# A change to a kernel

A Trainium2 kernel in Tile. Each change is traced through the code before it is run; then its result is given, and at the end why.

## The inputs

From the reference program:

~~~python
D_MODEL = 1024
BATCH = 1
SEQ = 1024
DEPTH = 2
HEAD_DIM = 64
ROPE_THETA = 10000.0
EPS = 1e-6
N_MIXERS = 2
DIL_GROUPS = ((128, 1), (512, 4), (2048, 16))
N_DIL_GROUPS = len(DIL_GROUPS)
DIL_HEADS = D_MODEL // HEAD_DIM
DIL_WIDTH = DIL_HEADS * HEAD_DIM
DIL_IN = 3 * N_DIL_GROUPS * DIL_WIDTH + DIL_WIDTH
DIFF_HEADS = D_MODEL // HEAD_DIM // 2
DIFF_QK_DIM = HEAD_DIM
DIFF_V_DIM = 2 * HEAD_DIM
DIFF_WIDTH = DIFF_HEADS * DIFF_V_DIM
DIFF_QK_WIDTH = 2 * DIFF_HEADS * DIFF_QK_DIM
DIFF_IN = 2 * DIFF_QK_WIDTH + 2 * DIFF_WIDTH
Q_BLOCK = 128
N_DIL_LAYERS = (DEPTH + 1) // 2
N_DIFF_LAYERS = DEPTH // 2
kernel_name = "hybrid_dilated_diff_attention_trunk"
_drawn_inputs = setup_inputs
def setup_inputs(seed: int = 0) -> dict:
    key = jax.random.key(seed)
    ks = jax.random.split(key, 12)
    f32 = jnp.float32
    x = jax.random.normal(ks[0], (BATCH, SEQ, D_MODEL), f32)
    norm_pre = 1.0 + 0.05 * jax.random.normal(ks[1], (DEPTH, D_MODEL), f32)
    norm_post = 1.0 + 0.05 * jax.random.normal(ks[2], (DEPTH, D_MODEL), f32)
    dil_w_in = jax.random.normal(ks[3], (N_DIL_LAYERS, D_MODEL, DIL_IN), f32) * D_MODEL ** -0.5
    dil_w_out = jax.random.normal(ks[4], (N_DIL_LAYERS, DIL_WIDTH, D_MODEL), f32) * DIL_WIDTH ** -0.5
    diff_w_in = jax.random.normal(ks[5], (N_DIFF_LAYERS, D_MODEL, DIFF_IN), f32) * D_MODEL ** -0.5
    diff_w_out = jax.random.normal(ks[6], (N_DIFF_LAYERS, DIFF_WIDTH, D_MODEL), f32) * DIFF_WIDTH ** -0.5
    diff_lambda_q1 = 0.1 * jax.random.normal(ks[7], (N_DIFF_LAYERS, DIFF_QK_DIM), f32)
    diff_lambda_k1 = 0.1 * jax.random.normal(ks[8], (N_DIFF_LAYERS, DIFF_QK_DIM), f32)
    diff_lambda_q2 = 0.1 * jax.random.normal(ks[9], (N_DIFF_LAYERS, DIFF_QK_DIM), f32)
    diff_lambda_k2 = 0.1 * jax.random.normal(ks[10], (N_DIFF_LAYERS, DIFF_QK_DIM), f32)
    diff_subln = 1.0 + 0.05 * jax.random.normal(ks[11], (N_DIFF_LAYERS, DIFF_V_DIM), f32)
    return {"x": x, "norm_pre": norm_pre, "norm_post": norm_post,
            "dil_w_in": dil_w_in, "dil_w_out": dil_w_out,
            "diff_w_in": diff_w_in, "diff_w_out": diff_w_out,
            "diff_lambda_q1": diff_lambda_q1, "diff_lambda_k1": diff_lambda_k1,
            "diff_lambda_q2": diff_lambda_q2, "diff_lambda_k2": diff_lambda_k2,
            "diff_subln": diff_subln}
def setup_inputs(seed=0):
    import zlib
    import numpy as np
    out = dict(_drawn_inputs(seed))
    spreads = {}
    factors = {'diff_lambda_q2': 23.962,
     'diff_lambda_k2': 46.168,
     'diff_lambda_q1': 8.0,
     'diff_lambda_k1': 8.0}
    for name, (base, spread) in spreads.items():
        noise = np.random.default_rng([zlib.crc32(name.encode()), seed]).standard_normal(out[name].shape)
        drawn = base * np.exp(spread * noise) if base else spread * noise
        out[name] = __import__('jax').numpy.asarray(drawn.astype(out[name].dtype))
    for name, factor in factors.items():
        out[name] = (out[name] * factor).astype(out[name].dtype)
    return out
~~~

## The kernel

This version passes the check below.

~~~python
import math
from contextlib import ExitStack
import numpy as np
import concourse.bass as bass
import concourse.tile as tile
from concourse import mybir
from concourse._compat import with_exitstack
F32 = mybir.dt.float32
F32R = mybir.dt.float32r
AF = mybir.ActivationFunctionType
ALU = mybir.AluOpType
AX = mybir.AxisListType
PSUM = bass.MemoryType.PSUM
DRAM = bass.MemoryType.DRAM
P = 128
T = 1024
D = 1024
KT = D // P
NB = T // P
HD = 64
NG = 3
EPS = 1e-6
NEG = -1.0e30
QSCALE = HD ** -0.5
LAMBDA_INIT = 0.8 - 0.6 * math.exp(-0.3 * 1)
SQ_SHIFT = 2.0 ** -32
SQ_CLAMP = 2.0 ** 40
SQ_LIMIT = 2.0 ** 64
LN_LIMIT = 2.0 ** 62
LEAD0, RATE0 = 1.9, 2.2
LEAD1, RATE1 = 1.9, 1.2
def tables():
    tok = np.arange(T)
    expo = -np.arange(0, HD, 2, dtype=np.float32) / np.float32(HD)
    freqs = np.power(np.float32(10000.0), expo).astype(np.float32)
    ang = (tok.astype(np.float32)[None, :] * freqs[:, None]).astype(np.float32)
    cos, sin = np.cos(ang).astype(np.float32), np.sin(ang).astype(np.float32)
    sc = np.float32(QSCALE)
    cos = np.stack([cos * sc, cos * sc, cos, cos], axis=1).reshape(128, T)
    sin = np.stack([sin * sc, sin * sc, sin, sin], axis=1).reshape(128, T)
    def add(ok):
        return np.where(ok, 0.0, NEG).astype(np.float32)
    p = np.arange(128)
    prev = add(p[None, :] >= p[:, None])
    cur = add(p[None, :] <= p[:, None])
    pair = add((p[None, :] <= p[:, None]) & ((p[None, :] - p[:, None]) % 2 == 0))
    zero = np.zeros((128, 512), np.float32)
    return {
        "cos": np.ascontiguousarray(cos),
        "sin": np.ascontiguousarray(sin),
        "masks": np.ascontiguousarray(np.concatenate([prev, cur, pair], axis=1)),
        "maskd": np.ascontiguousarray(np.concatenate([zero, cur], axis=1)),
        "ident": np.eye(128, dtype=np.float32),
        "ones": np.ones((128, 128), np.float32),
    }
@with_exitstack
def trunk(ctx: ExitStack, tc: tile.TileContext, a: dict, out: bass.AP):
    nc = tc.nc
    ctx.enter_context(tc.manual_schedule(engines={mybir.EngineType.PE}))
    x_v = a["x"][0].rearrange("(n p) c -> n p c", p=P)
    out_v = out[0].rearrange("(n p) c -> n p c", p=P)
    dram = ctx.enter_context(tc.tile_pool(name="dram", bufs=1, space=DRAM))
    v0_d = dram.tile([NG, 16, NB, P, P], F32, name="v0_d")
    v1_d = dram.tile([8, NB, P, 2 * P], F32, name="v1_d")
    st_d = dram.tile([16, NG, 2, T], F32, name="st_d")
    wt_d = dram.tile([16, NG, T], F32, name="wt_d")
    y_d = [dram.tile([KT, P, T], F32, name=f"y_d{l}") for l in range(2)]
    sil_d = [dram.tile([KT, P, T], F32, name=f"sil_d{l}") for l in range(2)]
    qk_d = dram.tile([32, 4, 2, 32, T], F32, name="qk_d")
    h1_d = dram.tile([NB, P, D], F32, name="h1_d")
    keep = ctx.enter_context(tc.tile_pool(name="keep", bufs=1))
    wp = ctx.enter_context(tc.tile_pool(name="wp", bufs=3))
    ps = ctx.enter_context(tc.tile_pool(name="ps", bufs=2, space=PSUM))
    XH = keep.tile([P, KT, T], F32R, name="XH")
    XL = keep.tile([P, KT, T], F32R, name="XL")
    ident = keep.tile([P, P], F32, name="ident")
    nc.sync.dma_start(ident, a["ident"])
    def low(eng, o, full, hi):
        eng.tensor_tensor(o, full, hi.bitcast(F32), ALU.subtract)
    turn = [0]
    def alt():
        turn[0] += 1
        return nc.vector if turn[0] % 2 else nc.gpsimd
    def rstd(pool, ss, scale, tag):
        v = pool.tile([P, 1], F32, tag=tag + "v", name="v")
        r = pool.tile([P, 1], F32, tag=tag + "r", name="r")
        t = pool.tile([P, 1], F32, tag=tag + "t", name="t")
        nc.vector.tensor_scalar(v, ss, scale, EPS, ALU.mult, ALU.add)
        nc.scalar.activation(r, v, AF.Ln)
        nc.scalar.activation(r, r, AF.Exp, scale=-0.5)
        nc.vector.scalar_tensor_tensor(t, r, r, v, ALU.mult, ALU.mult)
        nc.vector.tensor_scalar(t, t, -0.5, 1.5, ALU.mult, ALU.add)
        nc.vector.tensor_mul(r, r, t)
        return r
    def normed(pool, rows, g_b):
        ss = pool.tile([P, 1], F32, tag="ss", name="ss")
        xn = pool.tile([P, D], F32, tag="xn", name="xn")
        nc.scalar.activation(xn, rows, AF.Square, accum_out=ss)
        r = rstd(pool, ss, 1.0 / D, "pre")
        nc.vector.scalar_tensor_tensor(xn, rows, r, g_b, ALU.mult, ALU.mult)
        return xn
    def to_xt(xn, n, tag):
        for c in range(2):
            pt = ps.tile([P, 512], F32, tag=tag, name="pt_x")
            for j in range(4):
                kt = 4 * c + j
                nc.tensor.transpose(
                    out=pt[:, ts(j)], in_=xn[:, ts(kt)], identity=ident
                )
            src = pt.rearrange("p (j q) -> p j q", j=4)
            hi = XH[:, 4 * c : 4 * c + 4, ts(n)]
            nc.scalar.copy(hi, src)
            low(nc.vector, XL[:, 4 * c : 4 * c + 4, ts(n)], src, hi)
    def exp_and_ln():
        tc.keep_in_program_order(nc.scalar.preload_act_table_set("natural_log_exp_and_others"))
    def ts(j, w=P):
        return slice(j * w, (j + 1) * w)
    def bcast_row(pool, src, tag):
        t = pool.tile([P, D], F32, tag=tag, name=tag, bufs=1)
        nc.sync.dma_start(t, src.partition_broadcast(P))
        return t
    def raw_tile(shape):
        return wp.tile(shape, F32, tag="raw", name="raw", bufs=2)
    def w_tiles(shape):
        return (
            wp.tile(shape, F32R, tag="wh", name="wh"),
            wp.tile(shape, F32R, tag="wl", name="wl"),
        )
    def split(wh, wl, raw):
        nc.scalar.copy(wh, raw)
        low(alt(), wl, raw, wh)
    def w_cols(w, c0, nc_):
        return w[:, c0 : c0 + nc_].rearrange("(k p) c -> p k c", p=P)
    def load_cols(w, c0):
        raw = raw_tile([P, KT, P])
        nc.sync.dma_start(raw, w_cols(w, c0, P))
        return raw
    def v_unit(w, c0, xh_, xl_, dst):
        parts = []
        for c in range(2):
            raw = raw_tile([P, 4, 256])
            nc.sync.dma_start(
                raw, w[4 * c * P : 4 * (c + 1) * P, c0 : c0 + 256].rearrange("(k p) c -> p k c", p=P)
            )
            wh, wl = w_tiles([P, 4, 256])
            split(wh, wl, raw)
            parts.append((wh, wl))
        for b2 in range(NB // 2):
            pv = ps.tile([P, 512], F32, tag="pj", name="pv")
            for e in range(2):
                o = pv[:, ts(e, 256)]
                k = 0
                for kt in range(KT):
                    wh, wl = (t[:, kt % 4, :] for t in parts[kt // 4])
                    xh, xl = xh_[:, kt, ts(2 * b2 + e)], xl_[:, kt, ts(2 * b2 + e)]
                    for l, r_ in ((xh, wh), (xh, wl), (xl, wh)):
                        nc.tensor.matmul(o, lhsT=l, rhs=r_, start=k == 0, stop=k == 3 * KT - 1)
                        k += 1
                        yield 256
            dst(b2, pv)
    written = set()
    def qk_unit(pool, unit, w, cq, ck, sub=1, on_pool=False):
        raws = [load_cols(w, cq), load_cols(w, ck)]
        tiles = []
        for half in range(2):
            wh, wl = w_tiles([P, KT, P])
            for s, raw in enumerate(raws):
                src = raw.rearrange("p k (h e f) -> p k h e f", h=2, e=2)[:, :, :, half, :]
                dh = wh.rearrange("p k (f s h) -> p k s h f", s=2, h=2)[:, :, s]
                dl = wl.rearrange("p k (f s h) -> p k s h f", s=2, h=2)[:, :, s]
                split(dh, dl, src)
            tiles.append((wh, wl))
        r = pool.tile([P, 2, T], F32, tag="r", name="r", bufs=1)
        for c in range(2):
            tok = ts(c, 512)
            pp = []
            for half in range(2):
                o = ps.tile([P, 512], F32, tag="pj", name="pqk")
                yield from project(o, *tiles[half], tok)
                pp.append(o)
            nat = (lambda t: t) if sub == 1 else (lambda t: t.rearrange("p (a r) -> p a r", r=sub))
            put = lambda t: t.rearrange("p (r c a) -> p c a r", r=sub, c=2)[:, c]
            if sub == 1:
                put = lambda t: t[:, tok]
            x, eng = pp, nc.vector
            if on_pool:
                x, eng = [pool.tile([P, 512], F32, tag="x", name="x") for _ in range(2)], nc.gpsimd
                for i in range(2):
                    nc.scalar.copy(x[i], pp[i])
            t1, t3, t2, t4 = (pool.tile([P, 512], F32, tag="t", name="t", bufs=3) for i in range(4))
            eng.tensor_mul(t1, x[0], cos[:, tok])
            eng.tensor_mul(t3, x[0], sin[:, tok])
            eng.tensor_mul(t2, x[1], sin[:, tok])
            nc.gpsimd.tensor_sub(put(r[:, 0, :]), nat(t1), nat(t2))
            eng.tensor_mul(t4, x[1], cos[:, tok])
            nc.gpsimd.tensor_add(put(r[:, 1, :]), nat(t4), nat(t3))
        written.add(unit)
        for e in range(2):
            nc.sync.dma_start(qk_d[unit, :, e].rearrange("s f t -> f s t"), r[:, e, :])
    def heads_in(pool, unit, h):
        stack = []
        for s in range(2):
            t = pool.tile([P, T], F32, tag="qs", name="qs")
            src = qk_d[unit, 2 * s + h].rearrange("e f t -> (e f) t")
            for i in range(2):
                nc.sync.dma_start(t[64 * i : 64 * i + 64], src)
            stack.append(t)
        qs, ks = stack
        qh, ql, ka = (pool.tile([P, T], F32R, tag=t, name=t) for t in ("qh", "ql", "ka"))
        nc.scalar.copy(qh, qs)
        nc.scalar.copy(ka, ks)
        low(nc.gpsimd, ql, qs, qh)
        low(nc.vector, ka[64:], ks[64:], ka[64:])
        return qh, ql, ka
    def project(o, wh, wl, tok):
        k = 0
        for kt in range(KT):
            for l, r_ in ((wh, XH), (wh, XL), (wl, XH)):
                nc.tensor.matmul(o, lhsT=l[:, kt, :], rhs=r_[:, kt, tok], start=k == 0, stop=k == 3 * KT - 1)
                k += 1
                yield 512
    def gate_unit(pool, layer, w, c0, f):
        raw = load_cols(w, c0)
        wh, wl = w_tiles([P, KT, P])
        split(wh, wl, raw)
        for c in range(2):
            o = ps.tile([P, 512], F32, tag="pj", name="pg")
            yield from project(o, wh, wl, ts(c, 512))
            s = pool.tile([P, 512], F32, tag="sil", name="sil")
            nc.scalar.activation(s, o, AF.Silu)
            nc.sync.dma_start(sil_d[layer][f, :, ts(c, 512)], s)
    def run(gen):
        for _ in gen:
            pass
    class Filler:
        def __init__(self, gen):
            self.gen, self.credit = gen, 0.0
        def __call__(self, cycles):
            self.credit += cycles
            while self.gen is not None and self.credit > 0:
                try:
                    cost = next(self.gen)
                except StopIteration:
                    self.gen = None
                    return
                if cost is None:
                    self.credit = 0.0
                    return
                self.credit -= cost
        def until(self, unit):
            while unit not in written:
                self.credit -= next(self.gen)
        def rest(self):
            if self.gen is not None:
                run(self.gen)
                self.gen = None
    stored = set()
    def put_y(layer, kt, c, y):
        tok = ts(c, 512)
        if kt == KT - 1:
            nc.scalar.copy(XH[:, kt, tok], y)
            low(nc.vector, XL[:, kt, tok], y, XH[:, kt, tok])
        else:
            nc.sync.dma_start(y_d[layer][kt, :, tok], y)
            if c:
                stored.add((layer, kt))
    def out_block(n, banks, kt, wh, wl):
        for k, (l, r_) in enumerate(((XH, wh), (XH, wl), (XL, wh))):
            for c in range(2):
                nc.tensor.matmul(
                    banks[c], lhsT=l[:, kt, ts(n)], rhs=r_[:, ts(c, 512)],
                    start=kt == 0 and k == 0, stop=kt == KT - 1 and k == 2,
                )
                yield 512
    def out_banks(n):
        return [ps.tile([P, 512], F32, tag=("pj", "s", "pt")[n % 3], name="po") for _ in range(2)]
    def out_weights(pool, w, kt):
        raw = raw_tile([P, D])
        nc.sync.dma_start(raw, w[ts(kt), :])
        if pool is None:
            wh, wl = w_tiles([P, D])
        else:
            wh, wl = (pool.tile([P, D], F32R, tag=f"{t}{kt}", name=t, bufs=1) for t in ("owh", "owl"))
        split(wh, wl, raw)
        return wh, wl
    def out_first(layer, w, banks):
        banks += out_banks(0)
        for kt in range(KT - 1):
            while (layer, kt) not in stored:
                yield None
            yr = raw_tile([P, T])
            nc.sync.dma_start(yr, y_d[layer][kt])
            split(XH[:, kt, :], XL[:, kt, :], yr)
            yield from out_block(0, banks, kt, *out_weights(None, w, kt))
    RESIDENT = 6
    def out_rest(pool, w, banks, finish):
        run(out_block(0, banks, KT - 1, *out_weights(None, w, KT - 1)))
        later, ws = [finish(0, *banks)], {}
        for blocks in ((1, 2), (3, 4), (5, 6), (7,)):
            banks = {n: out_banks(n) for n in blocks}
            for kt in range(KT):
                if kt < RESIDENT and kt not in ws:
                    ws[kt] = out_weights(pool, w, kt)
                wt = ws[kt] if kt in ws else out_weights(None, w, kt)
                for n in blocks:
                    run(out_block(n, banks[n], kt, *wt))
            ready, later = later, []
            for n in blocks:
                later.append(finish(n, *banks[n]))
            if blocks == (7,):
                return ready + later
            for f in ready:
                if f is not None:
                    f()
    def post_norm(pool, p0, p1, g_b, res):
        s2 = pool.tile([P, 2], F32, tag="s2", name="s2")
        ss = pool.tile([P, 1], F32, tag="pss", name="pss")
        t = pool.tile([P, D], F32, tag="pn", name="pn")
        for c, p_ in enumerate((p0, p1)):
            nc.scalar.activation(t[:, ts(c, 512)], p_, AF.Square, accum_out=s2[:, c : c + 1])
        nc.vector.tensor_add(ss, s2[:, 0:1], s2[:, 1:2])
        r = rstd(pool, ss, 1.0 / D, "post")
        for c, p_ in enumerate((p0, p1)):
            nc.vector.scalar_tensor_tensor(
                t[:, ts(c, 512)], p_, r, g_b[:, ts(c, 512)], ALU.mult, ALU.mult
            )
        nc.gpsimd.tensor_add(t, t, res)
        return t
    w0 = a["dil_w_in"][0]
    SUB = (1, 4, 8)
    def by_residue(t, sub):
        return t.rearrange("p (a r) -> p r a", r=sub)
    with tc.tile_pool(name="v0", bufs=3) as vp:
        XBH = vp.tile([P, KT, T], F32R, name="XBH", bufs=1)
        XBL = vp.tile([P, KT, T], F32R, name="XBL", bufs=1)
        def values0(g, quads):
            xh_, xl_ = (XH, XL) if g == 0 else (XBH, XBL)
            for qd in quads:
                def dst(b2, pv, qd=qd):
                    vs = vp.tile([P, 2, 4, 2, HD], F32R, tag="v", name="vs")
                    src = pv.rearrange("p (b h f) -> p (b h) f", b=2, h=4)
                    hi = vs.rearrange("p b h e f -> p (b h) e f")
                    nc.scalar.copy(hi[:, :, 0, :], src)
                    low(nc.vector, hi[:, :, 1, :], src, hi[:, :, 0, :])
                    for e in range(2):
                        nc.sync.dma_start(
                            v0_d[g, 4 * qd : 4 * qd + 4, 2 * b2 + e].rearrange("h k c -> k h c"),
                            vs[:, e].rearrange("p h e f -> p h (e f)").bitcast(F32),
                        )
                yield from v_unit(w0, 2 * NG * D + g * D + qd * 256, xh_, xl_, dst)
        def reorder(sub):
            for kt in range(KT):
                for i, (d_, s_) in enumerate(((XBH, XH), (XBL, XL))):
                    o = d_[:, kt, :].rearrange("p (r a) -> p r a", r=sub)
                    v = by_residue(s_[:, kt, :], sub).bitcast(F32)
                    if i == 0:
                        nc.scalar.copy(o, v)
                    else:
                        alt().tensor_copy(o, v)
        exp_and_ln()
        with tc.tile_pool(name="start", bufs=2) as sp:
            g_b = bcast_row(sp, a["norm_pre"][0], "g_b")
            v = values0(0, (0,))
            for n in range(NB):
                xb = sp.tile([P, D], F32, tag="xb", name="xb")
                nc.sync.dma_start(xb, x_v[n])
                to_xt(normed(sp, xb, g_b), n, "pt")
                if n >= 2 and n % 2 == 0:
                    for _ in range(48):
                        next(v)
            run(v)
        run(values0(0, (1,)))
        reorder(SUB[1])
        for f in range(4):
            run(gate_unit(vp, 0, w0, 3 * NG * D + f * P, f))
        run(values0(1, range(4)))
        reorder(SUB[2])
        for f in range(4, 8):
            run(gate_unit(vp, 0, w0, 3 * NG * D + f * P, f))
        run(values0(0, (2, 3)))
        run(values0(2, range(4)))
    cos = keep.tile([P, T], F32, name="cos")
    sin = keep.tile([P, T], F32, name="sin")
    nc.sync.dma_start(cos, a["cos"])
    nc.sync.dma_start(sin, a["sin"])
    exp_and_ln()
    with tc.tile_pool(name="l0", bufs=2) as lp:
        masks = lp.tile([P, 384], F32, tag="masks", name="masks", bufs=1)
        nc.sync.dma_start(masks, a["masks"])
        mask = [masks[:, 0:256], masks[:, 0:256], masks[:, 256:384]]
        class Head:
            def __init__(self, pr, g, h):
                self.pr, self.g, self.h = pr, g, h
                self.pb, self.pt, self.parts = {}, {}, {}
            def load(self):
                self.fin = heads_in(lp, NG * self.pr + self.g, self.h)
                self.vt = lp.tile([P, NB, P], F32R, tag="v", name="vt")
                nc.sync.dma_start(
                    self.vt.bitcast(F32), v0_d[self.g, 2 * self.pr + self.h].rearrange("b k c -> k b c"))
            def column(self, b):
                return 4 * (b % 2) + b // 2 if self.g == 1 else b
            def keys(self, b):
                alone = self.g == 2 or (b == 0 if self.g == 0 else b % 2 == 0)
                return (b, 1) if alone else (b - 1, 2)
            def scores(self, c):
                qh, ql, ka = self.fin
                st = self.st
                sc = ps.tile([P, 512], F32, tag="s", name="sc")
                pm = lp.tile([P, 512], F32, tag="pm", name="pm", bufs=4)
                nm = lp.tile([P, 2], F32, tag="nm", name="nm")
                cost = 0
                jobs = []
                for b in (2 * c, 2 * c + 1):
                    k0, nk = self.keys(b)
                    w_ = nk * P
                    cols = slice(256 * (b % 2), 256 * (b % 2) + w_)
                    kv = ka[:, k0 * P : k0 * P + w_]
                    for k, q in enumerate((qh, ql)):
                        nc.tensor.matmul(sc[:, cols], lhsT=q[:, ts(b)], rhs=kv, start=k == 0, stop=k == 1)
                        cost += 256
                    for i in range(nk):
                        self.pb[b, k0 + i] = pm[:, cols.start + i * P : cols.start + (i + 1) * P]
                    jobs.append((b % 2, cols, w_, self.column(b)))
                for e, cols, w_, j in jobs:
                    m = mask[self.g]
                    nc.vector.tensor_tensor_reduce(
                        pm[:, cols], sc[:, cols], m[:, m.shape[1] - w_ :], 1.0, -3.0e38,
                        ALU.add, ALU.max, st[:, 0, j : j + 1])
                    nc.vector.tensor_scalar_mul(nm[:, e : e + 1], st[:, 0, j : j + 1], -1.0)
                    nc.scalar.activation(
                        pm[:, cols], pm[:, cols], AF.Exp, bias=nm[:, e : e + 1],
                        accum_out=st[:, 1, j : j + 1])
                return cost
            def transposes(self, c):
                tp = ps.tile([P, 512], F32, tag="pt", name="tp")
                n = 0
                for kb in (2 * c, 2 * c + 1):
                    for b in (kb, kb + 1):
                        if (b, kb) in self.pb:
                            self.pt[kb, b] = n
                            nc.tensor.transpose(out=tp[:, ts(n)], in_=self.pb.pop((b, kb)), identity=ident)
                            n += 1
                w_ = n * P
                ph = lp.tile([P, 512], F32R, tag="ph", name="ph")
                pl = lp.tile([P, 512], F32R, tag="pl", name="pl")
                nc.scalar.copy(ph[:, :w_], tp[:, :w_])
                low(nc.vector, pl[:, :w_], tp[:, :w_], ph[:, :w_])
                self.parts[c] = (ph, pl)
                return 256 * n
            def product(self, c):
                cost = 0
                if c == 0:
                    self.up = [None, None]
                for kb in (2 * c, 2 * c + 1):
                    for half in range(2):
                        qs = [b for b in range(4 * half, 4 * half + 4) if (kb, b) in self.pt]
                        if not qs:
                            continue
                        first = self.up[half] is None
                        if first:
                            self.up[half] = ps.tile([P, 512], F32, tag="u", name="up")
                        at = self.pt[kb, qs[0]]
                        for src in self.parts[c]:
                            nc.tensor.matmul(
                                self.up[half][:, (qs[0] - 4 * half) * P : (qs[-1] + 1 - 4 * half) * P],
                                lhsT=self.vt[:, kb, :], rhs=src[:, at * P : (at + len(qs)) * P],
                                start=first, stop=False, skip_group_check=True)
                            first = False
                            cost += 256
                if c % 2:
                    self.store(c // 2)
                return cost
            def store(self, half):
                up, g = self.up[half], self.g
                ul = lp.tile([HD, 512], F32, tag="ul", name="ul", bufs=1)
                nc.scalar.copy(ul, up[HD:, :])
                uo = self.u[HD * self.h : HD * self.h + HD, :]
                n_ = SUB[g] // 2
                v = uo[:, ts(half, 512)] if g == 0 else by_residue(uo, SUB[g])[:, n_ * half : n_ * (half + 1), :]
                o3 = (lambda t: t) if g == 0 else (lambda t: t.rearrange("p (r a) -> p r a", r=n_))
                nc.vector.tensor_add(v, o3(up[:HD, :]), o3(ul))
        def put_stats(pr, g, st):
            if g == 0:
                tp = ps.tile([P, 512], F32, tag="pt", name="tps")
                nc.tensor.transpose(out=tp[:32, :P], in_=st.rearrange("p h e b -> p (h e b)"), identity=ident)
                sr = lp.tile([32, P], F32, tag="sr", name="sr")
                nc.vector.tensor_copy(sr, tp[:32, :P])
            for h in range(2):
                for e in range(2):
                    row = st_d[2 * pr + h, g, e]
                    if g == 0:
                        nc.sync.dma_start(
                            row.rearrange("(b q) -> b q", b=8), sr[16 * h + 8 * e : 16 * h + 8 * e + 8, :])
                    elif g == 1:
                        nc.sync.dma_start(
                            row.rearrange("(f q r) -> q f r", f=2, r=4),
                            st[:, h, e, :].rearrange("p (f r) -> p f r", f=2))
                    else:
                        nc.sync.dma_start(row.rearrange("(q r) -> q r", r=8), st[:, h, e, :])
        def joint(pr):
            s = lp.tile([P, NG, 2, 16], F32, tag="js", name="js")
            for h in range(2):
                nc.sync.dma_start(
                    s[64 * h : 64 * h + 64],
                    st_d[2 * pr + h].rearrange("g e (p i) -> p g e i", i=16))
            m, den = s[:, :, 0, :], s[:, :, 1, :]
            mx = lp.tile([P, 16], F32, tag="jm", name="jm")
            e = lp.tile([P, NG, 16], F32, tag="je", name="je")
            nc.vector.tensor_max(mx, m[:, 0, :], m[:, 1, :])
            nc.vector.tensor_max(mx, mx, m[:, 2, :])
            for g in range(NG):
                nc.vector.tensor_sub(e[:, g, :], m[:, g, :], mx)
            nc.scalar.activation(e, e, AF.Exp)
            nc.vector.tensor_mul(den, den, e)
            nc.vector.tensor_add(mx, den[:, 0, :], den[:, 1, :])
            nc.vector.tensor_add(mx, mx, den[:, 2, :])
            nc.vector.reciprocal(mx, mx)
            for g in range(NG):
                nc.vector.tensor_mul(e[:, g, :], e[:, g, :], mx)
            for h in range(2):
                nc.sync.dma_start(
                    wt_d[2 * pr + h].rearrange("g (p i) -> p g i", i=16), e[64 * h : 64 * h + 64])
        def combine(pr, us):
            for c in range(2):
                tok = ts(c, 512)
                for g in range(NG):
                    wb = lp.tile([P, 512], F32, tag="wb", name="wb", bufs=3)
                    for h in range(2):
                        nc.sync.dma_start(
                            wb[64 * h : 64 * h + 64], wt_d[2 * pr + h, g, tok].partition_broadcast(64))
                    alt().tensor_mul(us[g][:, tok], us[g][:, tok], wb)
                sil = lp.tile([P, 512], F32, tag="sil", name="sil_in")
                nc.sync.dma_start(sil, sil_d[0][pr, :, tok])
                y = us[0][:, tok]
                nc.gpsimd.tensor_add(y, y, us[1][:, tok])
                nc.gpsimd.tensor_add(y, y, us[2][:, tok])
                nc.vector.tensor_mul(y, y, sil)
                put_y(0, pr, c, y)
        units = [(pr, g) for pr in range(8) for g in range(NG)]
        def filler0():
            for i, (pr, g) in enumerate(units):
                yield from qk_unit(lp, i, w0, g * D + pr * P, NG * D + g * D + pr * P, SUB[g])
            yield from out_first(0, a["dil_w_out"][0], banks)
        heads = [Head(pr, g, h) for pr, g in units for h in range(2)]
        us, stats = {}, {}
        banks = []
        fill = Filler(filler0())
        fill(LEAD0 * 96 * 512)
        fill.credit = 0.0
        fill.until(0)
        heads[0].load()
        nst = 4 * len(heads)
        for i in range(nst + 3):
            if i < nst:
                hd, c = heads[i // 4], i % 4
                if c == 0 and hd.h == 0:
                    stats[hd.pr, hd.g] = lp.tile([P, 2, 2, NB], F32, tag="st", name="st")
                    us[hd.pr, hd.g] = lp.tile([P, T], F32, tag="u", name="u", bufs=3)
                if c == 0:
                    hd.st, hd.u = stats[hd.pr, hd.g][:, hd.h], us[hd.pr, hd.g]
                if c == 1 and i // 4 + 1 < len(heads):
                    nxt = heads[i // 4 + 1]
                    fill.until(NG * nxt.pr + nxt.g)
                    nxt.load()
                fill(RATE0 * hd.scores(c))
            if 0 <= i - 2 < nst:
                hd, c = heads[(i - 2) // 4], (i - 2) % 4
                fill(RATE0 * hd.transposes(c))
                if c == 3 and hd.h == 1:
                    put_stats(hd.pr, hd.g, stats.pop((hd.pr, hd.g)))
                    if hd.g == NG - 1:
                        joint(hd.pr)
            if 0 <= i - 3 < nst:
                hd, c = heads[(i - 3) // 4], (i - 3) % 4
                fill(RATE0 * hd.product(c))
                if c == 3 and hd.h == 1 and hd.g == NG - 1:
                    combine(hd.pr, [us.pop((hd.pr, g)) for g in range(NG)])
        fill.rest()
    with tc.tile_pool(name="o0", bufs=2) as op:
        gp = bcast_row(op, a["norm_post"][0], "gp")
        gn = bcast_row(op, a["norm_pre"][1], "gn")
        def finish0(n, p0, p1):
            xb = op.tile([P, D], F32, tag="xb", name="xb")
            nc.sync.dma_start(xb, x_v[n])
            h = post_norm(op, p0, p1, gp, xb)
            nc.sync.dma_start(h1_d[n], h)
            xn = normed(op, h, gn)
            return lambda: to_xt(xn, n, "u")
        held = out_rest(op, a["dil_w_out"][0], banks, finish0)
        w1 = a["diff_w_in"][0]
        with tc.tile_pool(name="v1", bufs=3) as vp:
            ones_f = vp.tile([P, P], F32, tag="onesf", name="ones_f", bufs=1)
            nc.sync.dma_start(ones_f, a["ones"])
            ones = keep.tile([P, P], F32R, name="ones")
            nc.scalar.copy(ones, ones_f)
            subln = keep.tile([P, 1], F32, name="subln")
            nc.sync.dma_start(subln, a["diff_subln"][0].rearrange("(d o) -> d o", o=1))
            nc.vector.tensor_scalar_mul(subln, subln, (1.0 - LAMBDA_INIT) * SQ_SHIFT)
            lqk = []
            for nm_ in ("q1", "k1", "q2", "k2"):
                t = vp.tile([P, HD], F32, tag="l" + nm_, name="l" + nm_, bufs=1)
                nc.sync.dma_start(t, a["diff_lambda_" + nm_][0].partition_broadcast(P))
                lqk.append(t)
            lsum = vp.tile([P, 2], F32, tag="lsum", name="lsum", bufs=1)
            for i in range(2):
                nc.vector.tensor_tensor_reduce(
                    lqk[2 * i], lqk[2 * i], lqk[2 * i + 1], 1.0, 0.0, ALU.mult, ALU.add, lsum[:, i : i + 1])
            nc.scalar.activation(lsum, lsum, AF.Exp)
            lam = keep.tile([P, 1], F32, name="lam")
            nc.vector.tensor_sub(lam, lsum[:, 0:1], lsum[:, 1:2])
            nc.vector.tensor_scalar_add(lam, lam, LAMBDA_INIT)
            for v2 in range(4):
                def dst(b2, pv, v2=v2):
                    vs = vp.tile([P, 2, 2, 2, P], F32R, tag="v", name="vs")
                    src = pv.rearrange("p (b h f) -> p (b h) f", b=2, h=2)
                    hi = vs.rearrange("p b h e f -> p (b h) e f")
                    nc.scalar.copy(hi[:, :, 0, :], src)
                    low(nc.vector, hi[:, :, 1, :], src, hi[:, :, 0, :])
                    for e in range(2):
                        nc.sync.dma_start(
                            v1_d[2 * v2 : 2 * v2 + 2, 2 * b2 + e].rearrange("h k c -> k h c"),
                            vs[:, e].rearrange("p h e f -> p h (e f)").bitcast(F32),
                        )
                v = v_unit(w1, 2 * D + v2 * 256, XH, XL, dst)
                if v2 == 0:
                    for n, f in zip((96, 0, 48), held):
                        for _ in range(n):
                            next(v)
                        f()
                run(v)
            for f in range(8):
                run(gate_unit(vp, 1, w1, 3 * D + f * P, f))
    exp_and_ln()
    with tc.tile_pool(name="l1", bufs=2) as lp:
        md = lp.tile([P, 640], F32, tag="md", name="md", bufs=1)
        nc.sync.dma_start(md, a["maskd"])
        class DiffHead:
            def __init__(self, h):
                self.h = h
                self.pm, self.stat, self.pt, self.bank = {}, {}, {}, [None, None]
            def load(self, part):
                fill.until(24 + self.h)
                if part == 0:
                    self.fin = []
                    self.vt = []
                    for j in range(2):
                        vt = lp.tile([P, 4, 2, P], F32R, tag="v", name="vt", bufs=3)
                        nc.sync.dma_start(
                            vt.bitcast(F32),
                            v1_d[self.h, 4 * j : 4 * j + 4].rearrange("b k (e c) -> k b e c", e=2))
                        self.vt.append(vt)
                self.fin.append(heads_in(lp, 24 + self.h, part))
            def scores(self, i, s):
                wq = (i + 1) * P
                qh, ql, ka = self.fin[s]
                pm = lp.tile([P, T], F32, tag=f"pm{s}", name=f"pm{s}", bufs=4 - 3 * s)
                mx = lp.tile([P, 4], F32, tag=f"mx{s}", name=f"mx{s}")
                nch = (wq + 511) // 512
                cost = 0
                for j in range(nch):
                    w_ = min(512, wq - 512 * j)
                    sc = ps.tile([P, 512], F32, tag="s", name="sc")
                    kv = ka[:, 512 * j : 512 * j + w_]
                    for k, q in enumerate((qh, ql)):
                        nc.tensor.matmul(sc[:, :w_], lhsT=q[:, ts(i)], rhs=kv, start=k == 0, stop=k == 1)
                        cost += max(w_, 256)
                    m_ = md[:, 640 - w_ :] if j == nch - 1 else md[:, :512]
                    nc.vector.tensor_tensor_reduce(
                        pm[:, 512 * j : 512 * j + w_], sc[:, :w_], m_, 1.0, -3.0e38,
                        ALU.add, ALU.max, mx[:, j : j + 1])
                if nch == 2:
                    nc.vector.tensor_max(mx[:, 0:1], mx[:, 0:1], mx[:, 1:2])
                nc.vector.tensor_scalar_mul(mx[:, 2:3], mx[:, 0:1], -1.0)
                nc.scalar.activation(
                    pm[:, :wq], pm[:, :wq], AF.Exp, bias=mx[:, 2:3], accum_out=mx[:, 3:4])
                nc.vector.reciprocal(mx[:, 3:4], mx[:, 3:4])
                if s == 0:
                    self.pm[i], self.stat[i] = pm, mx
                else:
                    p0, m0 = self.pm[i], self.stat.pop(i)
                    nc.vector.tensor_mul(mx[:, 3:4], mx[:, 3:4], lam)
                    nc.vector.tensor_scalar_mul(pm[:, :wq], pm[:, :wq], mx[:, 3:4])
                    nc.vector.scalar_tensor_tensor(
                        p0[:, :wq], p0[:, :wq], m0[:, 3:4], pm[:, :wq], ALU.mult, ALU.subtract)
                return cost
            def transposes(self, c, k2):
                tp = ps.tile([P, 512], F32, tag="pt", name="tp")
                ph = lp.tile([P, 512], F32R, tag="ph", name="ph")
                pl = lp.tile([P, 512], F32R, tag="pl", name="pl")
                spans, used = [], 0
                for kb in (2 * k2, 2 * k2 + 1):
                    qs = [i for i in (2 * c, 2 * c + 1) if i >= kb]
                    for e, i in enumerate(qs):
                        nc.tensor.transpose(
                            out=tp[:, ts(used + e)], in_=self.pm[i][:, ts(kb)], identity=ident)
                    spans.append((kb, used, len(qs)))
                    used += len(qs)
                w_ = used * P
                nc.scalar.copy(ph[:, :w_], tp[:, :w_])
                low(nc.vector, pl[:, :w_], tp[:, :w_], ph[:, :w_])
                self.pt[c, k2] = (ph, pl, spans)
                return 256 * used
            def product(self, c, k2):
                half = c // 2
                if c % 2 == 0 and k2 == 0:
                    self.bank[half] = ps.tile([P, 512], F32, tag="u", name="ob")
                oc = self.bank[half][:, ts(c % 2, 256)]
                ph, pl, spans = self.pt.pop((c, k2))
                cost = 0
                for kb, at, n in spans:
                    cols = slice(at * P, (at + n) * P)
                    for k, (e, src) in enumerate(((0, ph), (1, ph), (0, pl))):
                        nc.tensor.matmul(
                            oc[:, 256 - n * P :], lhsT=self.vt[kb // 4][:, kb % 4, e, :], rhs=src[:, cols],
                            start=kb == 0 and k == 0, stop=kb == 2 * c + 1 and k == 2,
                            skip_group_check=True)
                        cost += 256
                if c % 2 and k2 == c:
                    self.squares(half)
                return cost
            def squares(self, half):
                os_ = lp.tile([P, 512], F32, tag="os", name="os_", bufs=1)
                sq = lp.tile([P, 512], F32, tag="sq", name="sq", bufs=1)
                sqh = lp.tile([P, 512], F32R, tag="yh", name="sqh", bufs=1)
                sql = lp.tile([P, 512], F32R, tag="yl", name="sql", bufs=1)
                nc.scalar.copy(os_, self.bank[half])
                nc.vector.tensor_scalar(sq, os_, SQ_SHIFT, SQ_CLAMP, ALU.mult, ALU.min)
                nc.vector.tensor_scalar_max(sq, sq, -SQ_CLAMP)
                nc.scalar.square(sq, sq)
                nc.scalar.copy(sqh, sq)
                low(nc.vector, sql, sq, sqh)
                self.sq = (os_, sq, sqh, sql)
            def norm(self, half):
                os_, sq, sqh, sql = self.sq
                sm = ps.tile([P, 512], F32, tag="pt", name="sm")
                nc.tensor.matmul(sm, lhsT=ones, rhs=sqh, start=True, stop=False)
                nc.tensor.matmul(sm, lhsT=ones, rhs=sql, start=False, stop=True)
                v = lp.tile([P, 512], F32, tag="x", name="nv")
                z = lp.tile([P, 512], F32, tag="x", name="nz")
                nc.vector.tensor_scalar(v, sm, 1.0 / P, EPS * SQ_SHIFT * SQ_SHIFT, ALU.mult, ALU.add)
                nc.vector.tensor_scalar(z, sm, SQ_LIMIT, None, ALU.is_lt)
                nc.vector.tensor_scalar_min(v, v, LN_LIMIT)
                nc.scalar.activation(sq, v, AF.Ln)
                nc.scalar.activation(sq, sq, AF.Exp, scale=-0.5)
                nc.gpsimd.tensor_mul(z, z, sq)
                nc.gpsimd.tensor_mul(v, v, sq)
                nc.gpsimd.tensor_mul(v, v, sq)
                nc.vector.tensor_scalar(v, v, -0.5, 1.5, ALU.mult, ALU.add)
                nc.gpsimd.tensor_mul(v, v, z)
                nc.vector.scalar_tensor_tensor(os_, os_, subln, v, ALU.mult, ALU.mult)
                sil = lp.tile([P, 512], F32, tag="sil", name="sil_in", bufs=1)
                nc.sync.dma_start(sil, sil_d[1][self.h, :, ts(half, 512)])
                nc.gpsimd.tensor_mul(os_, os_, sil)
                put_y(1, self.h, half, os_)
                return 1024
        def filler1():
            for h in range(8):
                yield from qk_unit(lp, 24 + h, w1, h * P, D + h * P, on_pool=True)
            yield from out_first(1, a["diff_w_out"][0], banks)
        heads = [DiffHead(h) for h in range(8)]
        banks = []
        fill = Filler(filler1())
        fill(LEAD1 * 96 * 512)
        fill.credit = 0.0
        fill.until(24)
        heads[0].load(0)
        heads[0].load(1)
        pairs = [(hd, c) for hd in heads for c in range(4)]
        norms = []
        for i in range(len(pairs) + 3):
            first, second = [], []
            if i < len(pairs):
                hd, c = pairs[i]
                for b in (2 * c, 2 * c + 1):
                    for s in range(2):
                        first.append(lambda hd=hd, b=b, s=s: hd.scores(b, s))
                if c >= 2 and hd.h < 7:
                    nxt = heads[hd.h + 1]
                    first.insert(2, lambda nxt=nxt, c=c: nxt.load(c - 2) or 0)
            if 0 <= i - 1 < len(pairs):
                hd, c = pairs[i - 1]
                for k2 in range(c + 2):
                    if k2 <= c:
                        second.append(lambda hd=hd, c=c, k2=k2: hd.transposes(c, k2))
                    if k2 >= 1:
                        second.append(lambda hd=hd, c=c, k2=k2: hd.product(c, k2 - 1))
                if c % 2:
                    norms.append((i + 1 + (c == 3), lambda hd=hd, c=c: hd.norm(c // 2)))
            if norms and norms[0][0] == i:
                second.append(norms.pop(0)[1])
            jobs = sorted(
                [((j + 0.5) / len(l) * (0.55, 1.0)[k], k, f)
                 for k, l in enumerate((first, second)) for j, f in enumerate(l)],
                key=lambda v: v[:2])
            for _, _, job in jobs:
                fill(RATE1 * job())
        fill.rest()
    with tc.tile_pool(name="o1", bufs=2) as op:
        gp = bcast_row(op, a["norm_post"][1], "gp")
        def finish1(n, p0, p1):
            hb = op.tile([P, D], F32, tag="hb", name="hb")
            nc.sync.dma_start(hb, h1_d[n])
            o = post_norm(op, p0, p1, gp, hb)
            nc.sync.dma_start(out_v[n], o)
        out_rest(op, a["diff_w_out"][0], banks, finish1)
_INS = ["x", "norm_pre", "norm_post", "dil_w_in", "dil_w_out", "diff_w_in", "diff_w_out",
        "diff_lambda_q1", "diff_lambda_k1", "diff_lambda_q2", "diff_lambda_k2", "diff_subln"]
_OUT = (1, T, D)
def kernel(**inputs):
    import concourse.bacc as bacc
    from concourse.bass_utils import run_bass_kernel_spmd
    nc = bacc.Bacc("TRN2", target_bir_lowering=False, num_devices=1)
    arrays, aps = {}, {}
    host = {n: np.ascontiguousarray(inputs[n]) for n in _INS}
    host.update(tables())
    for name, arr in host.items():
        arrays[f"in_{name}_dram"] = arr
        aps[name] = nc.dram_tensor(
            f"in_{name}_dram", arr.shape, mybir.dt.from_np(arr.dtype), kind="ExternalInput").ap()
    out = nc.dram_tensor("out_0_dram", _OUT, F32, kind="ExternalOutput").ap()
    with tile.TileContext(nc) as tc:
        trunk(tc, aps, out)
    r = run_bass_kernel_spmd(nc, [arrays], core_ids=[0])
    return r.results[0]["out_0_dram"]
TCARGS=dict(schedule_with_timeline_sim=True)
~~~

## The check

Each version is built for the chip and then run in the instruction-level simulator with its race detector on. The run must end, and the outputs must be finite and agree with the reference within bounds. A version can fail by a data race, a semaphore race, a deadlock, NaN or inf, wrong values, a read of memory that it has not written, or a refusal by the build. The simulator fills memory that was never written with NaN and refuses most reads of bytes that still belong to an earlier tile. Tile gives a tile its slot at its first write; tiles of one tag take their slots in the order in which the code first writes them, while other ready work may be reordered; a deadlock over slots is found when the kernel is built.

## Change 1, to the kernel above

~~~diff
--- before.py
+++ after.py
@@ -27,8 +27,8 @@
 SQ_CLAMP = 2.0 ** 40
 SQ_LIMIT = 2.0 ** 64
 LN_LIMIT = 2.0 ** 62
-LEAD0, RATE0 = 1.9, 2.2
-LEAD1, RATE1 = 1.9, 1.2
+LEAD0, RATE0, LATE0 = 1.9, 2.2, 2
+LEAD1, RATE1, LATE1 = 2.2, 1.05, 2
 def tables():
     tok = np.arange(T)
     expo = -np.arange(0, HD, 2, dtype=np.float32) / np.float32(HD)
@@ -187,7 +187,9 @@
                 x, eng = [pool.tile([P, 512], F32, tag="x", name="x") for _ in range(2)], nc.gpsimd
                 for i in range(2):
                     nc.scalar.copy(x[i], pp[i])
-            t1, t3, t2, t4 = (pool.tile([P, 512], F32, tag="t", name="t", bufs=3) for i in range(4))
+            t1, t2, t3, t4 = (
+                pool.tile([P, 512], F32, tag="t", name="t", bufs=3 - on_pool) if i < 2 or not on_pool
+                else x[i - 2] for i in range(4))
             eng.tensor_mul(t1, x[0], cos[:, tok])
             eng.tensor_mul(t3, x[0], sin[:, tok])
             eng.tensor_mul(t2, x[1], sin[:, tok])
@@ -219,15 +221,22 @@
                 nc.tensor.matmul(o, lhsT=l[:, kt, :], rhs=r_[:, kt, tok], start=k == 0, stop=k == 3 * KT - 1)
                 k += 1
                 yield 512
-    def gate_unit(pool, layer, w, c0, f):
+    def gate_unit(pool, layer, w, c0, f, among_exp=False):
         raw = load_cols(w, c0)
         wh, wl = w_tiles([P, KT, P])
         split(wh, wl, raw)
         for c in range(2):
             o = ps.tile([P, 512], F32, tag="pj", name="pg")
             yield from project(o, wh, wl, ts(c, 512))
-            s = pool.tile([P, 512], F32, tag="sil", name="sil")
-            nc.scalar.activation(s, o, AF.Silu)
+            s = pool.tile([P, 512], F32, tag="sil", name="sil", bufs=1 if among_exp else 3)
+            if among_exp:
+                nc.scalar.activation(s, o, AF.Exp, scale=-1.0)
+                nc.vector.tensor_scalar_add(s, s, 1.0)
+                for j in range(2):
+                    nc.vector.reciprocal(s[:, ts(j, 256)], s[:, ts(j, 256)])
+                nc.vector.tensor_mul(s, s, o)
+            else:
+                nc.scalar.activation(s, o, AF.Silu)
             nc.sync.dma_start(sil_d[layer][f, :, ts(c, 512)], s)
     def run(gen):
         for _ in gen:
@@ -375,7 +384,7 @@
             run(gate_unit(vp, 0, w0, 3 * NG * D + f * P, f))
         run(values0(1, range(4)))
         reorder(SUB[2])
-        for f in range(4, 8):
+        for f in range(4, 8 - LATE0):
             run(gate_unit(vp, 0, w0, 3 * NG * D + f * P, f))
         run(values0(0, (2, 3)))
         run(values0(2, range(4)))
@@ -529,7 +538,7 @@
                         nc.sync.dma_start(
                             wb[64 * h : 64 * h + 64], wt_d[2 * pr + h, g, tok].partition_broadcast(64))
                     alt().tensor_mul(us[g][:, tok], us[g][:, tok], wb)
-                sil = lp.tile([P, 512], F32, tag="sil", name="sil_in")
+                sil = lp.tile([P, 512], F32, tag="sil_in", name="sil_in", bufs=1)
                 nc.sync.dma_start(sil, sil_d[0][pr, :, tok])
                 y = us[0][:, tok]
                 nc.gpsimd.tensor_add(y, y, us[1][:, tok])
@@ -540,6 +549,9 @@
         def filler0():
             for i, (pr, g) in enumerate(units):
                 yield from qk_unit(lp, i, w0, g * D + pr * P, NG * D + g * D + pr * P, SUB[g])
+                if pr == 7 and g < LATE0:
+                    f = 8 - LATE0 + g
+                    yield from gate_unit(lp, 0, w0, 3 * NG * D + f * P, f, True)
             yield from out_first(0, a["dil_w_out"][0], banks)
         heads = [Head(pr, g, h) for pr, g in units for h in range(2)]
         us, stats = {}, {}
@@ -628,7 +640,7 @@
                             next(v)
                         f()
                 run(v)
-            for f in range(8):
+            for f in range(8 - LATE1):
                 run(gate_unit(vp, 1, w1, 3 * D + f * P, f))
     exp_and_ln()
     with tc.tile_pool(name="l1", bufs=2) as lp:
@@ -735,8 +747,8 @@
                 sm = ps.tile([P, 512], F32, tag="pt", name="sm")
                 nc.tensor.matmul(sm, lhsT=ones, rhs=sqh, start=True, stop=False)
                 nc.tensor.matmul(sm, lhsT=ones, rhs=sql, start=False, stop=True)
-                v = lp.tile([P, 512], F32, tag="x", name="nv")
-                z = lp.tile([P, 512], F32, tag="x", name="nz")
+                v = lp.tile([P, 512], F32, tag="yh", name="nv", bufs=1)
+                z = lp.tile([P, 512], F32, tag="yl", name="nz", bufs=1)
                 nc.vector.tensor_scalar(v, sm, 1.0 / P, EPS * SQ_SHIFT * SQ_SHIFT, ALU.mult, ALU.add)
                 nc.vector.tensor_scalar(z, sm, SQ_LIMIT, None, ALU.is_lt)
                 nc.vector.tensor_scalar_min(v, v, LN_LIMIT)
@@ -748,7 +760,7 @@
                 nc.vector.tensor_scalar(v, v, -0.5, 1.5, ALU.mult, ALU.add)
                 nc.gpsimd.tensor_mul(v, v, z)
                 nc.vector.scalar_tensor_tensor(os_, os_, subln, v, ALU.mult, ALU.mult)
-                sil = lp.tile([P, 512], F32, tag="sil", name="sil_in", bufs=1)
+                sil = lp.tile([P, 512], F32, tag="sil_in", name="sil_in", bufs=1)
                 nc.sync.dma_start(sil, sil_d[1][self.h, :, ts(half, 512)])
                 nc.gpsimd.tensor_mul(os_, os_, sil)
                 put_y(1, self.h, half, os_)
@@ -756,6 +768,8 @@
         def filler1():
             for h in range(8):
                 yield from qk_unit(lp, 24 + h, w1, h * P, D + h * P, on_pool=True)
+                if h >= 8 - LATE1:
+                    yield from gate_unit(lp, 1, w1, 3 * D + h * P, h, True)
             yield from out_first(1, a["diff_w_out"][0], banks)
         heads = [DiffHead(h) for h in range(8)]
         banks = []
@@ -787,7 +801,7 @@
                 if c % 2:
                     norms.append((i + 1 + (c == 3), lambda hd=hd, c=c: hd.norm(c // 2)))
             if norms and norms[0][0] == i:
-                second.append(norms.pop(0)[1])
+                second.insert(len(second) // 2, norms.pop(0)[1])
             jobs = sorted(
                 [((j + 0.5) / len(l) * (0.55, 1.0)[k], k, f)
                  for k, l in enumerate((first, second)) for j, f in enumerate(l)],
~~~

### Trace

1. Hunks in order.
- Constants: `LATE0 = LATE1 = 2`; `LEAD1` 1.9 to 2.2, `RATE1` 1.2 to 1.05.
- `qk_unit`: with `on_pool`, tag "t" drops to 2 slots, and `t3`, `t4` become `x[0]`, `x[1]`.
- `gate_unit`: `among_exp` branch with Exp, add, two reciprocals, multiply with PSUM `o`; tag "sil" gets 1 slot.
- Gates 6, 7 of layer 0 leave pool `v0`.
- `combine`: tile moves to tag "sil_in", 1 slot.
- `filler0`: gates 6, 7 emitted after units 21 and 22; they write `sil_d[0][6]`, `[7]`.
- Gates 6, 7 of layer 1 leave pool `v1`.
- `norm`: `v`, `z` move from tag "x" to "yh", "yl" (1 slot each, shared with `sqh`, `sql`); `sil` moves to "sil_in".
- `filler1`: gate h emitted after unit 24+h, h = 6, 7.
- The norm job moves to the middle of `second`.

2. Is `x` overwritten too early? Order: `t1 = x0*cos`, `t3 = x0*sin` (in place in x0, after its last other read), `t2 = x1*sin`, `sub(t1, t2)`, `t4 = x1*cos` (in place, after `t2`), `add(t4, t3)`. Each original value is read before it is replaced. `t1`, `t2` are two live tiles for two slots, both freed by `tensor_sub`. GpSimd touches SBUF only, since `x` is copied out by ScalarE. Without `on_pool`, four tiles share 3 slots and `t4` is written after `tensor_sub` frees two. Closed by the order of those lines.

3. New gate arithmetic: `s = exp(-o)`, `+1`, reciprocal, times `o`, which is o·sigmoid(o). `o` has spread near 1 (normed rows, weights scaled by D^-0.5), so Exp stays finite. `tensor_mul(s, s, o)` has one PSUM input; the Trainium skill's page "PSUM — Partial Sum Buffer" allows VectorE at most one. ScalarE's read of `o` precedes it through the chain on `s`. Exp is in the set loaded by `exp_and_ln`. Tag "sil" has 3 slots in `vp` (the pool default) and 1 in `lp`, with its former users renamed. Legal.

4. Layer 0: is `sil_d[0][6]` written before `combine(6)`? Heads are ordered unit by unit, two per unit. `combine(6)` runs at head 41, c = 3, so i − 3 = 167, i = 170. `fill.until(21)` runs at i = 165 (head 41, c = 1). `until(22)` runs at i = 173, too late, so the credit decides. The gate follows unit 21 in the generator and costs 48·512 = 24576.
Credit per head, in yields of 256: scores 16; transposes 15 (g0), 12 (g1), 8 (g2); product 18 (g0), 16 (g1), 16 (g2). Times 256·2.2: g0 49 → 27597, g1 44 → 24781, g2 40 → 22528. Per `pr`: 2·74906 = 149812 against 3·49152 = 147456 consumed. The filler starts 1.9 units ahead and gains about 2356 per `pr`.

5. Position at i = 170: scores have covered heads 0–41 and part of 42, so credit is about 7·149812 = 1048684, plus the lead 93389, total 1142073. Units 0–21 cost 22·49152 = 1081344; gate 6 ends at 1105920. Margin about 36000, beyond the lag of three steps of products. Gate 6 is traced first. `combine(7)` at i = 194 follows `until(23)` at i = 181, which passes gate 7 completely. Both reads have their writer.

6. Do the late gates read `XH` before `out_first` and `put_y` overwrite it? `out_first` is later in the same generator. `put_y` with kt = 7 writes `XH[:,7]` in `combine(7)`, after both gates. Closed for layer 0.

7. Layer 1 credit per head. Scores for i = 0..7 per s: 512, 512, 768, 1024, 1536, 1536, 1792, 2048 = 9728; doubled 19456. Transposes: 3+7+11+15 = 36 blocks, 9216. Products: 10 calls · 2 spans · 3 · 256 = 15360. Norms 2048. Sum 46080, times 1.05 = 48384, below the unit cost 49152. The filler loses 768 per head from a lead of 2.2·49152 = 108134.

8. `norm(0)` of head 6 reads `sil_d[1][6,:,0:512]`. Pair index 25 (c = 1) is handled at i = 26, norm due at i = 27. Gate 6 half 0 is stored once the generator passes 7·49152 + 12288 = 356352 (one extra yield). Credit through i = 26: six full heads 290304, less little, plus head 6 scores for c = 0..2 and second jobs for c = 0, 1: (2048+3584+6144 + 768+1536 + 1792+3072)·1.05 ≈ 19890; with the lead ≈ 418000. Also `load(0)` of head 7 at i = 26 calls `until(31)`, which runs gate 6 entirely. Written first.

9. `norm(0)` of head 7: pair 29, due at i = 31. Gate 7 follows unit 31; units and gate 6 end at 8·49152 + 24576 = 417792, half 0 of gate 7 at 430080, half 1 at 442368. `until` subtracts from the credit, so the position stays at least the total credit. Through i = 30: 7·48384 = 338688, plus 19890, plus 108134 = 466712. All seven earlier heads' jobs are done by then (norm(1) of head 6 at i = 30). 466712 exceeds 442368 by about 24000, so both halves are stored. `put_y(1, 7, 0)` overwrites `XH[:,7,0:512]` only after gate 7's matmuls are traced. No stall by `yield None` occurs before `out_first`, so no credit was dropped earlier.

10. Tags "yh"/"yl", one slot each: `sqh`, `sql` are read by the two `sm` matmuls only; `v`, `z` are written from `sm`, so the release precedes the write. The next `sqh` is written in `squares`. Is a `squares` traced between another `squares` and its `norm`? `squares(0)` at i0+2, norm(0) at i0+3; `squares(1)` at i0+4; norm(1) due 4+1+1 = i0+6, the same step as the next head's `squares(0)`. There `second` is T0, T1, P0, P1; insertion at index 2 puts norm before P1, which calls `squares`. `self.sq` is per head. With the old append, norm came after that `squares`, while `os` has one slot.

11. Correction of step 10: pair index p is handled at i = p+1; c = 3 at p = i0+3, i = i0+4, so the due step is i+1+1 = i0+6 as computed, and the next head's c = 1 (p = i0+5) also runs at i0+6. For old code: its `squares` would write `os_` (1 slot) before norm(1) in trace order. ScalarE and VectorE are scheduled by Tile, so norm's work could move ahead, PE waiting on nothing from `squares`; the disagreement resolves. The new order is the more direct one: norm frees `os`, `sq`, `v`, `z` first.

12. Tag "pt" (2 slots): `sm` sits between T1 and P0; `tp` tiles are freed by their copies, `sm` by the writes of `v`, `z`, whose slots depend only on the `sm` matmuls. No cycle. Tag "pj": gate tiles are freed by `tensor_mul`, whose `s` slot waits on a DMA only.

13. Space. Pool `l1`: "t" −2 KiB, "sil_in" +2 KiB, net zero; "yh"/"yl" sizes unchanged. Pool `l0`: "sil" 4 KiB becomes 2+2. No growth. Mixed F32R and F32 under one tag have equal size; whether the builder objects to an F32 write in a slot also used for F32R, the Trainium skill does not say.

14. Weighing. No fault follows from the lines. The riskiest new access is the read of `sil_d[1][7]` in `norm`, with the overwrite of `XH[:,7]` beside it; `LEAD1 = 2.2` in `fill(LEAD1 * 96 * 512)` closes it with about 24000 of margin. The version should pass.

Verdict before the run: it passes the check (chance of passing: 80 in 100).

### Result

The version passed the check.

## Why change 1 passed

A near version deadlocked:

~~~text
DeadlockException: Deadlock detected!
Tile vt_16855 (needed by I-16856, InstDMACopy from kernel.py::660) is waiting for a slot of tag 'v' of pool 'l1' (bufs=3); all of that tag's slots are held by vt_16287, vt_16289, vt_16853.
Tile sil_in_17148 (needed by I-17149, InstDMACopy from kernel.py::764) is waiting for a slot of tag 'sil_in' (without tag= or offset=, a tile's tag is its name) of pool 'l1' (bufs=1); all of that tag's slots are held by sil_in_16974.
Tile os__16945 (needed by I-16949, InstTensorCopy from kernel.py::738) is waiting for a slot of tag 'os' of pool 'l1' (bufs=1); all of that tag's slots are held by os__16721.
[cut]
~~~

From that version to this one:

~~~diff
--- before.py
+++ after.py
@@ -802,5 +802,5 @@
                     norms.append((i + 1 + (c == 3), lambda hd=hd, c=c: hd.norm(c // 2)))
             if norms and norms[0][0] == i:
-                second.append(norms.pop(0)[1])
+                second.insert(len(second) // 2, norms.pop(0)[1])
             jobs = sorted(
                 [((j + 0.5) / len(l) * (0.55, 1.0)[k], k, f)
~~~

The weakest place is `norm`, whose `v` and `z` now share the one-slot tags "yh" and "yl" with `sqh` and `sql`. The deciding rule is Tile's, stated with the check: tiles of one tag are first written in code order.

A head's `norm(1)` is due in the step that runs the next head's c = 1. That step's list is transposes 0, transposes 1, product 0, product 1, and the last job calls `squares`. `second.insert(len(second) // 2, ...)` puts `norm` at index 2, ahead of it.

With `second.append`, the new `sqh` precedes the old `v` in "yh". That `sqh` derives from the new `os_`, which needs the single "os" slot. The old `os_` keeps the slot until after `scalar_tensor_tensor(os_, os_, subln, v, ...)`, which needs `v`. The cycle is closed.

The message fits: `os__16945` waits for the slot of `os__16721`. The waits of `sil_in_17148` and `vt_16855` are likely consequences. The printed part does not name "yh", so that link is read from the code. Found while building, this deadlock yields no program.

The original kernel also used `append`. There `v` and `z` had tag "x", so no tag order put them behind the new `sqh`.

The trace in hindsight. The forecast was right. Step 10 decided it: it found `norm(1)` and the next head's `squares(0)` in one step, with index 2 ahead of the product that calls `squares`. Two details are false, neither changing the verdict. Step 10 says `sqh` is read by the `sm` matmuls only, but `low(nc.vector, sql, sq, sqh)` reads it too, before them. Step 12 places `sm` between T1 and P0, which holds only for `norm(1)` beside a following head; `norm(0)` enters a list of six at index 3, between P0 and T2. The credits recount, with margins near 36000 and 24000.

Step 11 explained the old `append` by Tile's reordering of ready work, which the check allows, but missed tag "x" as its protection. It called the new order only "more direct", though "yh" and "yl" make it necessary. Step 14 therefore ranked the `sil_d[1][7]` read as riskiest and left out the place the near version broke. A smaller `LEAD1` is not run. Step 13's doubt about F32 and F32R under one tag is settled for the build and simulator, not the chip.

To carry over. When a late stage's temporaries move onto a one-slot tag that an earlier stage of the next item also writes, list that tag's first writes in code order. Check that no earlier write waits for a slot that only the later stage frees.
